# A change to a kernel

A Trainium2 kernel in raw Bass. Each change is traced through the code before it is run; then its result is given, and at the end why.

## The inputs

From the reference program:

~~~python
D_MODEL = 1024
BATCH = 1
SEQ = 256
DEPTH = 2
HEAD_DIM = 64
BLOCK = 128
A_Q_HEADS = 8
A_KV_HEADS = 2
A_GROUP = A_Q_HEADS // A_KV_HEADS
A_WINDOW = 128
B_HEADS = 8
C_HEADS = 16
C_PATTERNS = ((128, 1), (512, 4), (2048, 16))
MEM_LEN = 256
X_HEADS = 4
X_HEAD_DIM = D_MODEL // X_HEADS
D_FF = 2816
RMS_EPS = 1e-6
A_Q_W = A_Q_HEADS * HEAD_DIM
A_KV_W = A_KV_HEADS * HEAD_DIM
B_W = B_HEADS * HEAD_DIM
EVEN_IN = A_Q_W + 2 * A_KV_W + 3 * B_W
EVEN_MIX = A_Q_W + B_W
ODD_IN = 3 * C_HEADS * HEAD_DIM
ODD_MIX = C_HEADS * HEAD_DIM
EPS = 1e-6
A_HEADS = 8
A_DHEAD = 64
A_QK = A_HEADS * 2 * A_DHEAD
A_V = A_HEADS * 2 * A_DHEAD
Q_BLOCK = 128
M_HEADS = 8
M_DQK = 64
M_DV = 128
M_QK = M_HEADS * M_DQK
M_V = M_HEADS * M_DV
CONV_K = 4
CHUNK = 64
F_BIAS_OFFSET = 3.0
FFN_SCALE = 0.5
SPLIT_SIZES = [A_QK, A_QK, A_V, M_QK, M_QK, M_V, M_V, M_HEADS, M_HEADS, 2 * D_MODEL]
SPLIT_IDX = [int(v) for v in np.cumsum(SPLIT_SIZES)[:-1]]
C_IN = int(sum(SPLIT_SIZES))
def setup_inputs(seed=0):
    out = dict(first_inputs(seed))
    for name, value in second_inputs(seed + 1).items():
        if name != "x":
            out[name + "_2"] = value
    return out
def setup_inputs(seed=0):
    import zlib
    import numpy as np
    out = dict(_drawn_inputs(seed))
    spreads = {}
    factors = {'ffn1_norm': 2.839,
     'ev_q_gain': 8.0,
     'ev_k_gain': 8.0,
     'od_q_gain': 8.0,
     'od_k_gain': 8.0,
     'xa_norm': 8.0,
     'xa_mem_norm': 7.409,
     'xa_q_gain': 8.0,
     'xa_k_gain': 8.0,
     'ffn2_norm': 3.619,
     'attn_lam_q1_2': 34.71,
     'conv_b_2': 32.739,
     'igate_b_2': 200.0,
     'gate_b_2': 64.0,
     'ffn2_norm_post_2': 19.989,
     'ev_sinks': 8.0,
     'ffn1_norm_pre_2': 8.0,
     'ffn1_norm_post_2': 8.0,
     'mix_norm_pre_2': 5.994,
     'attn_lam_q2_2': 7.668,
     'attn_lam_k2_2': 8.0,
     'attn_norm_w_2': 8.0,
     'fgate_b_2': 4.374,
     'mlstm_norm_w_2': 8.0,
     'mix_norm_post_2': 8.0,
     'ffn2_norm_pre_2': 5.098}
    for name, (base, spread) in spreads.items():
        noise = np.random.default_rng([zlib.crc32(name.encode()), seed]).standard_normal(out[name].shape)
        drawn = base * np.exp(spread * noise) if base else spread * noise
        out[name] = __import__('jax').numpy.asarray(drawn.astype(out[name].dtype))
    for name, factor in factors.items():
        out[name] = (out[name] * factor).astype(out[name].dtype)
    return out
~~~

## The kernel

This version passes the check below. Parts that the changes do not touch are left out, as marked.

~~~python
import math
from contextlib import ExitStack
import numpy as np
import concourse.bass as bass
from concourse import mybir
F32 = mybir.dt.float32
F32R = mybir.dt.float32r
ALU = mybir.AluOpType
ACT = mybir.ActivationFunctionType
AX = mybir.AxisListType
P = 128
D = 1024
T = 256
C = D // P
# ... lines 15 to 31 left out
def vec_columns():
    at, n = {}, 0
    for name, k in ([(f"ffn{i}", 8) for i in range(8)] + [(f"post{i}", 8) for i in range(4, 8)]
                    + [(f"mix{i}", 8) for i in range(4)] + [(f"mixpost{i}", 8) for i in range(2)]
                    + [(f"xa{i}", 8) for i in range(2)] + [(f"mem{i}", 8) for i in range(2)]
                    + [("evq", 1), ("evk", 1), ("odq", 1), ("odk", 1)]
# ... lines 38 to 86 left out
class Tally:
    def __init__(self):
        self.count = {}
    def next(self, sem, k=1):
        self.count[sem] = self.count.get(sem, 0) + k
        return self.count[sem]
    def so_far(self, sem):
        return self.count.get(sem, 0)
def build(nc, stream_d, x_d, mem_d, vec_d, con_d, biasa_d, biasc_d, heads_d, out_d, stages=STAGES):
    total = sum(TILES[s] for s, _ in stages)
    with ExitStack() as ctx:
        def sb(name, shape, dt=F32):
            return ctx.enter_context(nc.sbuf_tensor(name, shape, dt))
        def sem(name):
            return ctx.enter_context(nc.semaphore(name))
# ... lines 102 to 162 left out
        def gain(name, c=0):
            return vec[:, VEC[name] + c:VEC[name] + c + 1]
        def acc(c):
            return bank[c // 2][:, (c % 2) * T:(c % 2 + 1) * T]
        raw_loaded = [sem(f"raw_loaded{i}") for i in range(RAW)]
        hi_split, lo_split, tile_mm, acc_done = sem("hi_split"), sem("lo_split"), sem("tile_mm"), sem("acc_done")
        gate_read, up_read, first_scaled = sem("gate_read"), sem("up_read"), sem("first_scaled")
        silu_done, hmul_done, hhi_done, hlo_done = sem("silu_done"), sem("hmul_done"), sem("hhi_done"), sem("hlo_done")
        x_ready, sq_made, sq_first, sq_second = sem("x_ready"), sem("sq_made"), sem("sq_first"), sem("sq_second")
        ss_ready, root_ready, rstd_ready = sem("ss_ready"), sem("root_ready"), sem("rstd_ready")
        norm_hi, norm_lo, mem_hi, mem_lo = sem("norm_hi"), sem("norm_lo"), sem("mem_hi"), sem("mem_lo")
        rcol_mm, rcol_ready = sem("rcol_mm"), sem("rcol_ready")
        w_evac, v_ready = sem("w_evac"), sem("v_ready")
        hsq, hss, hroot, hrecip, h_bc, qk_ready = (sem("hsq"), sem("hss"), sem("hroot"), sem("hrecip"), sem("h_bc"),
                                                   sem("qk_ready"))
        wide_added = sem("wide_added")
        s_mm, max_done, exp_done, recip_done = sem("s_mm"), sem("max_done"), sem("exp_done"), sem("recip_done")
        p_ready, a_part, a_ready = sem("p_ready"), sem("a_part"), sem("a_ready")
        tr_done, pt_ready = sem("tr_done"), sem("pt_ready")
        o_done, o_hi, o_lo, o_out = sem("o_done"), sem("o_hi"), sem("o_lo"), sem("o_out")
        zb_mm, bounded, tb_ready, sp_ready = sem("zb_mm"), sem("bounded"), sem("tb_ready"), sem("sp_ready")
        af_mm, ex_ready = sem("af_mm"), sem("ex_ready")
        g_x, g_sp, g_rows, gcol_mm, gcol_ready = (sem("g_x"), sem("g_sp"), sem("g_rows"), sem("gcol_mm"),
                                                  sem("gcol_ready"))
        conv_ready, silu_qk = sem("conv_ready"), sem("silu_qk")
        mb_mm, st_mm, d_ready, wt_ready, eb_ready = (sem("mb_mm"), sem("st_mm"), sem("d_ready"), sem("wt_ready"),
                                                     sem("eb_ready"))
        pm_ready, nd_mm, hm_ready = sem("pm_ready"), sem("nd_mm"), sem("hm_ready")
# ... lines 191 to 196 stand in the diff
        x_loaded = [sem(f"x_loaded{half}") for half in range(2)]
        mem_loaded, bias_loaded = sem("mem_loaded"), sem("bias_loaded")
        act_step, dve_step, pool_step, out_done = sem("act_step"), sem("dve_step"), sem("pool_step"), sem("out_done")
        def groups_of(kind):
            if kind == "even":
                return [dict(maps=[([t], [4], slice(HD * m, HD * m + HD), t + 4 * m) for m in range(2)],
                             outs=[(m, HD * m, HD, HD * m, 0) for m in range(2)], dst=[t]) for t in range(4)]
            if kind == "odd":
                return [dict(maps=[([t], [8 + t], slice(HD * m, HD * m + HD), 2 * t + m) for m in range(2)],
                             outs=[(m, P * t + HD * m, HD, HD * m, 0) for m in range(2)], dst=[t]) for t in range(8)]
# ... lines 207 to 225 left out
        def head_norm_of(name, i, layer):
            if name in ("evq", "odq"):
                return halves, False, [gain(name)] * 2, 1.0, 1
            if name in ("evk", "odk"):
                return halves, False, [gain(name)] * 2, 1.0 / HD, 0
            if name == "xaq":
                return ones, True, [gain(f"xaq{layer}", e) for e in range(2)], 1.0, 2
            if name == "xak":
                return ones, True, [gain(f"xak{layer}", e) for e in range(2)], 1.0 / T, 0
            if name == "diff":
                return ones[:, 0:32], False, [gain(f"diffw{layer}")] * 2, 1.0 / (P * diff_scale(layer) ** 2), 3 + layer
            return ones[:, 0:32], False, [gain(f"lstmw{layer}", 2 * i + e) for e in range(2)], 1.0 / P, 6
        def batch_of(name, i):
            return (0, True) if name in ("evk", "xaq", "xak") else (i % 2, i % 2 == 1)
        def rows_of(name):
            return 32 if name == "evk" else P
        def spread_banks(name, i):
            if (name, i) == ("lstm", 3):
                return (STAT, 0)
            if name in ("diff", "lstm") or (name, i) == ("odk", 3):
                return (STAT, None)
            return (0, 1, 2, 3) if name in ("odq", "odk") and i == 1 else (2, 3)
        def before(kind, layer):
            def hs(name, i, a, b):
                return ("hs", name, i, layer, a, b)
            def hn(name, i, a, b):
                return ("hn", name, i, layer, a, b)
            def w(k, *where):
                return ("w", "a", "x", k, *where)
            def start(*tiles):
                return ("trio", "a", "x", tiles, (T_BANK, 0, 2) if kind == "xa" else None)
            def hb(name, *pairs):
                return ("hb", name, layer, pairs)
            def vh(i, half):
                return ("vh", "a" if kind == "odd" or kind == "even" else "b", "x" if kind in ("odd", "even") else "m", v, i, half)
            if kind == "even":
                return [start(0, 1, 2), w(3, 0), hs("evq", 0, 0, 1), w(4, 1), ("col", "x"), hn("evq", 0, 0, 1),
                        hs("evq", 1, 2, 3), ("mem",), vh(0, 0), hn("evq", 1, 2, 3), hs("evk", 0, 4, 4), vh(0, 1), hn("evk", 0, 4, 4),
                        vh(1, 0), hb("evq", (0, 0, 1), (1, 2, 3)), vh(1, 1), hb("evk", (0, 4, 4)), ("stat", "m"),
                        vh(2, 0), ("col", "m"), ("att",), vh(2, 1)]
            if kind == "odd":
                def q(i):
                    return ("odq", i, 2 * i, 2 * i + 1)
                def k(i):
                    return ("odk", i, 2 * i + 8, 2 * i + 9)
                return [start(0, 1, 2), w(3, 0), hs(*q(0)), w(8, 1), ("col", "x"), w(9), hs(*q(1)), hn(*q(0)), w(10),
                        hn(*q(1)), w(11), hs(*k(0)), w(4), hb("odq", q(0)[1:], q(1)[1:]), hs(*k(1)), w(5), hn(*k(0)),
                        hs(*q(2)), hn(*k(1)), w(6), w(7), hb("odk", k(0)[1:], k(1)[1:]), w(12), ("att",), hs(*q(3)), hn(*q(2)),
                        w(13), hn(*q(3)), w(14), hs(*k(2)), w(15), hb("odq", q(2)[1:], q(3)[1:]), hs(*k(3)), hn(*k(2)), vh(0, 0), hn(*k(3))]
            if kind == "xa":
                def q(i):
                    return ("xaq", i, 8 + 2 * i, 9 + 2 * i)
                def k(i):
                    return ("xak", i, 2 * i, 2 * i + 1)
                def wk(i):
                    return ("w", "b", "m", i)
                return [*(("mh", c, layer) for c in (0, 2, 4, 6)), start(8, 9, 10), w(11, 1), hs(*q(0)), w(12, 3), hs(*q(1)),
                        w(13), hn(*q(0)), w(14), hn(*q(1)), hs(*q(2)), w(15), wk(0), hn(*q(2)),
                        hs(*q(3)), wk(1), wk(2), hn(*q(3)), hs(*k(0)), wk(3), wk(4), hn(*k(0)), hs(*k(1)), wk(5), wk(6),
                        hs(*k(2)), hn(*k(1)), ("att",), wk(7), hs(*k(3)), vh(0, 0), hn(*k(2))]
            return ([start(0, 1, 48), w(2, 0), w(3, 1), ("col", "x")]
                    + [w(k) for k in range(4, 12)] + [("att",)] + [w(k) for k in range(12, 16)] + [("v", "a", "x", v, i) for i in range(4)])
        def between(kind, layer):
            if kind == "even":
                return [[("w", "a", "x", 5 + 2 * g), ("w", "a", "x", 6 + 2 * g)] for g in range(4)]
            if kind == "odd":
                out = [[("vh", "a", "x", v, (g + 1) // 2, (g + 1) % 2)] for g in range(7)] + [[]]
                out[1].insert(0, ("hb", "odk", layer, ((2, 12, 13), (3, 14, 15))))
                return out
            if kind == "xa":
                k3 = ("xak", 3, layer, 6, 7)
                return [[("vh", "b", "m", v, 0, 1), ("hn", *k3)]] + [[("v", "b", "m", v, g)] for g in range(1, 4)]
            rest = [("w", "a", "x", 16 + k) for k in range(8)] + [("v", "a", "x", v2, i) for i in range(4)]
            rest += [("w", "a", "x", 24 + k) for k in range(8)]
            return [rest[2 * g:2 * g + 2] for g in range(4)] + [rest[8 + 3 * g:11 + 3 * g] for g in range(4)]
        def lstm_between(h, layer):
            def diff(kind, i):
                return (kind, "diff", i, layer, 2 * i, 2 * i + 1)
            def long(kind, i):
                return (kind, "lstm", i, layer, 8 + 2 * i, 9 + 2 * i)
            def spread(name, i, first):
                return ("hb", name, layer, ((i, first, first + 1), (i + 1, first + 2, first + 3)))
            w0, w1 = ("w", "a", "x", 32 + 2 * h), ("w", "a", "x", 33 + 2 * h)
            return {0: [w0, diff("hs", 0), w1, diff("hs", 1)],
                    1: [diff("hn", 0), w0, diff("hs", 2), diff("hn", 1), w1, diff("hs", 3)],
                    2: [spread("diff", 0, 0), w0, w1],
                    3: [diff("hn", 2), w0, ("split", 0), ("split", 1), diff("hn", 3), w1],
                    4: [spread("diff", 2, 4), w0, long("hs", 0), w1],
                    5: [("split", 2), ("split", 3), w0, long("hn", 0), long("hs", 1), w1],
                    6: [long("hn", 1), w0, w1, spread("lstm", 0, 8)],
                    7: [w0, long("hs", 2), w1]}[h]
        def projection_between(k, layer):
            def long(kind, i):
                return (kind, "lstm", i, layer, 8 + 2 * i, 9 + 2 * i)
            last = ("hb", "lstm", layer, ((2, 12, 13), (3, 14, 15)))
            return {0: [("gated", 0), long("hn", 2)], 1: [("gated", 1), long("hs", 3)], 2: [long("hn", 3)], 4: [last],
                    5: [("gated", 2)], 6: [("gated", 3)]}.get(k, [])
        def hn_squares(name, g):
            if name in ("diff", "lstm"):
# ... lines 325 to 328 left out
        def _(sp):
            def load(n, slot):
                sp.dma_start(raw[:, slot, :], stream_d[n]).then_inc(raw_loaded[slot], 16)
            for n in range(3):
                load(n, n)
            for half in range(2):
                part = slice(half * C // 2, (half + 1) * C // 2)
                sp.dma_start(x[:, part, :], x_d[:, part, :]).then_inc(x_loaded[half], 16)
            load(3, 3)
            rounds = (total - RAW) // RAW
            with sp.Fori(0, rounds) as i:
                for k in range(RAW):
                    sp.wait_ge(lo_split, i * RAW + (k + 1))
                    load(i * RAW + (RAW + k), k)
# ... lines 343 to 349 stand in the diff
        @blk.tensor
        def _(pe):
            t = Tally()
            at = [0]
            turn = [0]
            last_read = [None, None]
            qk_of = {}
            evac_of = {}
            v_of = {}
            v_out = [None]
# ... lines 360 to 500 left out
            def ffn(k, after_mixer):
# ... lines 502 to 571 left out
                t.next(x_ready, C)
            def unit(kind, *u):
# ... lines 574 to 588 left out
                elif kind == "vh":
                    v_half(u[0], u[4])
                    v_of[u[3]] = t.so_far(v_ready)
                elif kind == "stat":
                    pe.wait_ge(hroot, t.so_far(hroot))
# ... lines 594 to 600 left out
                elif kind == "hn":
                    head_sums(*u)
                elif kind == "hb":
# ... lines 604 to 606 left out
            def head_sums(name, i, layer, a, b):
# ... lines 608 to 615 left out
                if pair == 0:
                    pe.wait_ge(root_ready, t.so_far(root_ready))
                    pe.wait_ge(hroot, t.so_far(hroot))
# ... lines 619 to 624 left out
                else:
                    tiles = range(1 if a == b else 2)
                    outs = [bank[STAT][64 * pair + 32 * e:64 * pair + 32 * e + 32, 0:T] for e in tiles]
                    for e in tiles:
                        last = mm(outs[e], mat, s[:, e, :], True, name != "lstm", True)
                    if name == "lstm":
                        for e in tiles:
                            last = mm(outs[e], mat, den2[:, 2 * i + e, :], False, True, True)
                last.then_inc(hss, 1)
                t.next(hss)
                if last_pair:
                    t.next(hroot)
                if wide:
                    t.next(hrecip)
                    qk_of[a] = qk_of[b] = t.next(qk_ready)
            def head_spread(name, layer, group):
                pe.wait_ge(hrecip, t.next(hrecip))
                r = recip_two[:, (t.so_far(hrecip) - 1) % 2, :]
                pe.wait_ge(qk_ready, t.so_far(qk_ready))
                spread = whole_of if name in ("diff", "lstm") else pairs_of
                outs = [bank[k] for k in spread_banks(name, group[-1][0]) if k is not None]
                if len(outs) == 1:
                    k = turn[0] % 2
                    turn[0] += 1
                    if last_read[k]:
                        pe.wait_ge(*last_read[k])
                    last_read[k] = (qk_ready, t.so_far(qk_ready) + len(group))
                    outs.append(bank[W_BANKS[k]])
                for p, (i, a, b) in enumerate(group):
                    qk_of[a] = qk_of[b] = t.next(qk_ready)
                    if p and len(outs) == 2:
                        pe.wait_ge(h_bc, t.so_far(h_bc))
# ... lines 657 to 662 left out
                if STAT in spread_banks(name, group[-1][0]):
                    stat_read[0] = t.so_far(qk_ready)
            def attention(kind, layer):
# ... lines 666 to 689 left out
                def values(g):
# ... lines 691 to 693 left out
                    if g == 0:
                        pe.wait_ge(hroot, t.so_far(hroot))
# ... lines 696 to 807 left out
            def lstm(layer):
# ... lines 809 to 811 left out
                pe.wait_ge(hroot, t.so_far(hroot))
# ... lines 813 to 853 left out
            def tail(buf, ready, read_by=x_ready):
# ... lines 855 to 857 left out
            def tail_part(tile, hi, lo, c0, c1):
                if c0 == 0:
                    tail_out[tile] = (w_bank(x_ready, 1) if tile < 2 else bank[TAIL_BANK], at[0] % RING)
                    t.next(x_ready, int(tile >= 2))
# ... lines 862 to 871 left out
            def mixer(kind, layer):
# ... lines 873 to 895 left out
                if kind != "mix":
# ... lines 897 to 899 left out
                    for _ in range(C - 3):
                        w_next("b", x_ready)
# ... lines 902 to 904 left out
                lstm(layer)
# ... lines 906 to 917 left out
                t.next(x_ready, C)
# ... lines 919 to 930 left out
        def _(act):
# ... lines 932 to 965 left out
            def high(hi, source, name, c, signal):
                nc.scalar.activation(hi[:, c, :], source, ACT.Copy, scale=gain(name, c)).then_inc(signal, 1)
# ... lines 968 to 972 left out
            def square(c, source):
                nc.scalar.activation(sq[:, c, :], source, ACT.Square).then_inc(sq_made, 1)
            def token_scale(factor, e, following):
                scale = rt[:, 0, 0:T]
                root(scale, factor, e)
                if following:
                    act.wait_ge(root_ready, t.so_far(root_ready))
                    nc.scalar.activation(rt[:, 1, 0:T], scale, ACT.Square, scale=math.sqrt(EPS * D / P))\
                        .then_inc(floor_made, 1)
            def pre_root(out, stat=STAT):
                root(out, 1.0 / D, 6 if rescaled[0] else 0, stat)
            def x_high(name, c):
                act.wait_ge(x_ready, t.next(x_ready))
                if name:
                    high(high_of["a"], x[:, c, :], name, c, norm_hi)
                    square(c, x[:, c, :])
            def ffn(k, following, after_mixer):
                base, n0 = k * FJ, at[0]
                def silu(jj, ready, count):
                    act.wait_ge(ready, count)
                    nc.scalar.activation(sil[:, jj, :], sil[:, jj, :], ACT.Silu).then_inc(silu_done, 1)
                def h_high(jj, J, to=None):
                    act.wait_ge(hmul_done, J + 1)
                    nc.scalar.copy(high_of["b"][:, to or jj, :], hmid[:, jj, :]).then_inc(hhi_done, 1)
                def step(u, n, J, splits, last=False):
                    if splits:
# ... lines 999 to 1031 left out
                if following or k >= 4:
                    warm(ACT.Sqrt)
                if k >= 4:
# ... lines 1035 to 1041 left out
                    token_scale(4.0 / D, 5, following)
                for c in range(C):
                    x_high(following, c)
            def unit(kind, *u):
# ... lines 1046 to 1057 left out
                elif kind in ("v", "vh"):
# ... lines 1059 to 1079 left out
                elif kind == "hs":
# ... lines 1081 to 1083 left out
                elif kind == "hn":
                    head_root(*u)
                elif kind == "hb":
                    name, _, group = u
                    turn[0] += None in spread_banks(name, group[-1][0])
                    for _, a, b in group:
                        qk_of[a] = qk_of[b] = t.next(qk_ready)
                        t.next(h_bc)
                    spread_of.append(t.so_far(h_bc))
# ... lines 1093 to 1101 left out
            def head_squares(name, i, layer, a, b):
# ... lines 1103 to 1106 left out
                if name == "lstm":
                    act.wait_ge(hm_ready, hm_base[0] + 2 * i + 2)
                elif name == "diff":
# ... lines 1110 to 1118 left out
            def head_root(name, i, layer, a, b):
# ... lines 1120 to 1126 left out
                if wide:
                    qk_of[a] = qk_of[b] = t.next(qk_ready)
                    spread_of.append(None)
# ... lines 1130 to 1134 left out
                nc.scalar.activation(rt[0:rows, n % 2, 0:T], bank[STAT][0:rows, 0:T], ACT.Sqrt, bias=eps[0:rows, e:e + 1],
                                     scale=factor).then_inc(hroot, 1)
            def attention(kind, layer):
# ... lines 1138 to 1144 left out
                def exps(g):
                    if g >= 2:
                        act.wait_ge(recip_done, base[recip_done] + g - 1)
                    for m, (_, _, _, head) in enumerate(groups[g]["maps"]):
                        k = 2 * (g % 2) + m
                        act.wait_ge(max_done, base[max_done] + nm * g + m + 1)
                        if kind == "even":
                            nc.scalar.activation(es[:, k, :], nmx[:, k, :], ACT.Exp,
                                                 bias=gain("sinks", head)).then_inc(act_step, 1)
                            t.next(act_step)
                        for b, (lo, hi) in enumerate(spans(kind)):
                            p = score[:, g % 2, m, lo:hi]
                            source, sign = (bank[2 * (g % 2)][:, lo:hi], 1.0) if kind == "xa" else (p, -1.0)
                            last = nc.scalar.activation(p, source, ACT.Exp, bias=nmx[:, k, b:b + 1], scale=sign,
# ... lines 1159 to 1225 left out
            def lstm(layer):
# ... lines 1227 to 1248 left out
            def merge_gates(layer, c0, c1):
                for c in range(c0, c1):
                    nc.scalar.activation(z[:, 32 + c, :], z[:, 32 + c, :], ACT.Sigmoid,
                                         bias=gain(f"gateb{layer}", c)).then_inc(gate_ready, 1)
            def mixer(kind, layer, following):
# ... lines 1254 to 1269 left out
                if kind != "mix":
                    for c in range(C):
# ... lines 1272 to 1274 left out
                        if c:
                            x_high(following, c - 1)
                    turn[0] += C if kind == "even" else C - 1
                    x_high(following, C - 1)
                    return
                lstm(layer)
# ... lines 1281 to 1304 left out
                token_scale(1.0 / D, 0, following)
                for c in range(C):
                    x_high(following, c)
            split_to(3)
            act.wait_ge(dve_step, n_consts)
# ... lines 1310 to 1319 left out
            for (stage, index), following in zip(stages, gains_after(stages)):
                if stage == "ffn":
                    ffn(index, following, previous != "ffn")
                else:
                    mixer(stage, index, following)
# ... lines 1325 to 1327 left out
        def _(dve):
# ... lines 1329 to 1337 left out
            def chain(ins):
                ins.then_inc(dve_step, 1)
                dve.wait_ge(dve_step, t.next(dve_step))
# ... lines 1341 to 1359 left out
            def low(hi, lo, source, name, c, made, signal):
                dve.wait_ge(made, t.next(made))
                nc.vector.scalar_tensor_tensor(lo[:, c, :], source, gain(name, c), hi[:, c, :].bitcast(F32),
                                               ALU.mult, ALU.subtract).then_inc(signal, 1)
            def add_squares():
                base = t.so_far(sq_made)
                t.next(sq_made, C)
                for c in range(C // 2 + 1, C):
                    dve.wait_ge(sq_made, base + c + 1)
                    chain(nc.vector.tensor_tensor(sq[:, C // 2, :], sq[:, C // 2, :], sq[:, c, :], ALU.add))
                dve.wait_ge(sq_first, t.next(sq_first))
                nc.vector.tensor_tensor(sq[:, C // 2, :], sq[:, C // 2, :], sq[:, 0, :], ALU.add).then_inc(sq_second, 1)
# ... lines 1372 to 1376 left out
            def fold_squares():
                dve.wait_ge(sq_made, t.next(sq_made, C))
                for n in (4, 2, 1):
                    chain(nc.vector.tensor_tensor(sq[:, 0:n, :], sq[:, 0:n, :], sq[:, n:2 * n, :], ALU.add))
                dve.wait_ge(floor_made, t.next(floor_made))
                nc.vector.tensor_tensor(sq[:, 0, :], sq[:, 0, :], rt[:, 1, 0:T], ALU.add).then_inc(sq_second, 1)
            def part_of_squares():
                base = t.so_far(sq_made)
                for c in range(1, C - 2):
                    dve.wait_ge(sq_made, base + c + 1)
                    ins = nc.vector.tensor_tensor(sq[:, 0, :], sq[:, 0, :], sq[:, c, :], ALU.add)
# ... lines 1388 to 1392 left out
            def restore_x():
                for c in range(C):
                    ins = nc.vector.tensor_tensor(x[:, c, :], x[:, c, :], rstd["m"][:, :], ALU.mult)
                    if c < C - 1:
                        ins.then_inc(dve_step, 1)
                        t.next(dve_step)
                chain(ins)
            def residual(c, source, factor):
                nc.vector.scalar_tensor_tensor(x[:, c, :], source, factor, x[:, c, :], ALU.mult, ALU.add)\
                    .then_inc(x_ready, 1)
            def last_norm(source, name):
                r = rt[:, 0, 0:T]
                factors(r)
                temp = z[:, 16:24, :]
# ... lines 1407 to 1421 stand in the diff
                temp = z[:, 16:24, :]
                def scaled(c):
                    if c == 0 or not shared and c < C:
                        chain(nc.vector.tensor_tensor(temp[:, c, :], x[:, c, :], rt[:, 0, 0:T], ALU.mult))
                def add(c):
                    if c and shared:
                        dve.wait_ge(x_scaled, t.next(x_scaled))
                    nc.vector.scalar_tensor_tensor(x[:, c, :], source(c), gain(name, c), temp[:, c, :], ALU.mult, ALU.add)\
                        .then_inc(x_ready, 1)
                scaled(0)
                add(0)
                for c in range(C):
                    scaled(c + 1)
                    if c + 1 < C:
                        add(c + 1)
                    x_low(following, c, fold_squares)
            def ffn(k, following, after_mixer):
                base, n0 = k * FJ, at[0]
                r = rstd["x"][:, :]
                def gate_scale(j, n):
                    dve.wait_ge(tile_mm, n + 1)
                    nc.vector.tensor_tensor(sil[:, j % 2, :], gate_up_of(j, after_mixer)[0][:, 0:T], r, ALU.mult)\
                        .then_inc(gate_read, 1)
                def up_scale(j, n):
                    dve.wait_ge(tile_mm, n + 1)
                    nc.vector.tensor_tensor(hmid[:, j % 2, :], gate_up_of(j, after_mixer)[1][:, 0:T], r, ALU.mult)\
                        .then_inc(up_read, 1)
                def raw_copy(out, source, n, signal):
                    dve.wait_ge(tile_mm, n + 1)
                    nc.vector.tensor_copy(out, source).then_inc(signal, 1)
                def rescale(part, signal, count):
                    dve.wait_ge(signal, count)
                    nc.vector.tensor_tensor(part, part, r, ALU.mult).then_inc(first_scaled, 1)
                def product(jj, J, ready=up_read, count=None):
                    dve.wait_ge(ready, count or J + 1)
                    dve.wait_ge(silu_done, J + 1)
                    nc.vector.tensor_tensor(hmid[:, jj, :], sil[:, jj, :], hmid[:, jj, :], ALU.mult)\
# ... lines 1459 to 1510 left out
                if k >= 4:
                    part_of_squares()
                    if following:
                        post_norm(acc, f"post{k}", following, True)
                    else:
                        last_norm(acc, f"post{k}")
                else:
                    for c in range(C):
# ... lines 1519 to 1523 left out
                        x_low(following, c - 1)
                    x_low(following, C - 1)
                t.next(acc_done, 3)
                t.next(x_ready, C)
            def unit(kind, *u):
                if kind == "w":
# ... lines 1530 to 1532 left out
                    if tile in stick_queries:
                        nc.vector.scalar_tensor_tensor(z[:, tile, :], out[:, 0:T], HD ** -0.5, rstd[norm][:, :],
                                                       ALU.mult, ALU.mult).then_inc(w_evac, 1)
                    else:
                        nc.vector.tensor_tensor(z[:, tile, :], out[:, 0:T], rstd[norm][:, :], ALU.mult).then_inc(w_evac, 1)
# ... lines 1538 to 1540 left out
                elif kind == "trio":
# ... lines 1542 to 1549 left out
                    for i, tile in enumerate(tiles):
                        if i == 2:
                            next_tile()
                        nc.vector.tensor_tensor(z[:, tile, :], outs[i][:, 0:T], rstd[norm][:, :], ALU.mult).then_inc(w_evac, 1)
# ... lines 1554 to 1561 left out
                elif kind == "vh":
# ... lines 1563 to 1574 left out
                elif kind == "hn":
                    head_reciprocal(*u)
                elif kind == "hb":
# ... lines 1578 to 1588 left out
            def head_reciprocal(name, i, layer, a, b):
                if not batch_of(name, i)[1]:
                    return
                dve.wait_ge(hroot, t.next(hroot))
                r = rt[0:rows_of(name), batch_count[0] % 2, 0:T]
                batch_count[0] += 1
                if name not in ("xaq", "xak"):
# ... lines 1596 to 1599 left out
                    nc.vector.scalar_tensor_tensor(both, both.bitcast(F32), odd_rows[0:rows, :], r, ALU.mult, ALU.add)\
# ... lines 1601 to 1607 left out
                nc.vector.scalar_tensor_tensor(z[:, a, :], z[:, a, :], gains[0], r, ALU.mult, ALU.mult).then_inc(dve_step, 1)
                t.next(dve_step)
                nc.vector.scalar_tensor_tensor(z[:, b, :], z[:, b, :], gains[1], r, ALU.mult, ALU.mult).then_inc(qk_ready, 1)
                t.next(qk_ready)
            def head_scale(name, layer, group):
                outs = [bank[k] for k in spread_banks(name, group[-1][0]) if k is not None]
                if len(outs) == 1:
                    outs.append(bank[W_BANKS[turn[0] % 2]])
                    turn[0] += 1
                dve.wait_ge(h_bc, t.next(h_bc, len(group)))
                for p, (i, a, b) in enumerate(group):
                    gains = head_norm_of(name, i, layer)[2]
                    for e, tile in enumerate((a,) if a == b else (a, b)):
                        r = outs[2 * p + e][:, 0:T] if len(outs) == 4 else outs[e][:, p * T:(p + 1) * T]
                        last = nc.vector.scalar_tensor_tensor(z[:, tile, :], z[:, tile, :], gains[e], r, ALU.mult, ALU.mult)
                        if e == 0 and a != b:
                            last.then_inc(dve_step, 1)
                            t.next(dve_step)
                    last.then_inc(qk_ready, 1)
                    t.next(qk_ready)
            def attention(kind, layer):
# ... lines 1629 to 1634 left out
                def biased(g):
                    for m, (_, _, _, head) in enumerate(groups[g]["maps"]):
# ... lines 1637 to 1639 left out
                        if kind == "xa":
                            chain(nc.vector.tensor_reduce(mx[:, k, :], src.rearrange("p (b n) -> p b n", b=2), AX.X, ALU.max))
                            nc.vector.tensor_scalar(nmx[:, k, :], mx[:, k, :], -1.0, None, ALU.mult).then_inc(max_done, 1)
# ... lines 1643 to 1645 left out
                        for b, (lo, hi) in enumerate(spans(kind)):
                            last = nc.vector.tensor_tensor_reduce(
                                score[:, g % 2, m, lo:hi], src[:, lo:hi], bias_of(kind, head)[:, lo:hi],
                                -(HD ** -0.5) if kind == "mix" else -1.0,
                                nsink[:, head:head + 1] if kind == "even" else -FAR, ALU.add, ALU.min, nmx[:, k, b:b + 1])
                            if b == 0:
                                last.then_inc(dve_step, 1)
                                t.next(dve_step)
                        last.then_inc(max_done, 1)
                def reciprocals(g):
# ... lines 1656 to 1658 left out
                    if kind == "even":
                        chain(nc.vector.tensor_tensor(sums, sums, es[:, k:k + nm, :], ALU.add))
                    last = nc.vector.reciprocal(out, sums)
                    if kind == "mix":
                        chain(last)
                        last = nc.vector.tensor_scalar(rr[:, k + 1, :], rr[:, k + 1, :], lam[:, 5:6], None, ALU.mult)
                    last.then_inc(recip_done, 1)
                def combine(g):
                    dve.wait_ge(a_part, base[a_part] + g + 1)
                    dve.wait_ge(recip_done, base[recip_done] + g + 1)
                    for b, (lo, hi) in enumerate(spans(kind)):
                        p0, p1 = (score[:, g % 2, m, lo:hi] for m in range(2))
                        last = nc.vector.scalar_tensor_tensor(p0, p0, rr[:, 2 * (g % 2), b:b + 1], p1, ALU.mult, ALU.add)
                        if b == 0:
                            last.then_inc(dve_step, 1)
                            t.next(dve_step)
# ... lines 1675 to 1718 left out
            def gates(layer, step):
                xf, e, g, m = hmid[0:8, 0, :], hmid[0:8, 1, :], sil[0:8, 0, :], sil[0:8, 1, :]
                if step == 0:
# ... lines 1722 to 1726 left out
                    nc.vector.tensor_scalar(xf, xf, vec[0:8, VEC[f"fb{layer}"]:VEC[f"fb{layer}"] + 1], -1.0,
                                            ALU.add, ALU.mult).then_inc(g_x, 1)
                elif step == 1:
                    dve.wait_ge(g_sp, t.next(g_sp))
                    dve.wait_ge(con_loaded, 32)
                    chain(nc.vector.scalar_tensor_tensor(e, xf, 0.0, e, ALU.max, ALU.add))
                    chain(nc.vector.tensor_tensor_scan(xf, con[0:8, CON['ones']:CON['ones'] + T], e, 0.0, ALU.mult, ALU.add))
                    chain(nc.vector.scalar_tensor_tensor(g, z[0:8, 48, :],
                                                         vec[0:8, VEC[f"ib{layer}"]:VEC[f"ib{layer}"] + 1],
                                                         xf, ALU.add, ALU.add))
# ... lines 1737 to 1740 left out
                else:
                    hi, lo = xf.bitcast(F32R), z[0:8, 48, :]
                    for source, at_m in ((m, 0), (e, 64)):
                        chain(nc.vector.tensor_copy(hi, source))
                        chain(nc.vector.tensor_copy(rows_two[at_m:at_m + 8, :], xf))
                        chain(minus(lo, source, hi))
# ... lines 1747 to 1750 left out
            def lambda_sums(layer):
                first = VEC[f"lam{layer}"]
                for i in range(2):
                    q = vec[:, first + 128 * i:first + 128 * i + HD]
                    k = vec[:, first + 128 * i + HD:first + 128 * i + 2 * HD]
                    chain(nc.vector.tensor_tensor(lamt[:, :], q, k, ALU.mult))
                    last = nc.vector.tensor_reduce(lam[:, i:i + 1], lamt[:, :], AX.X, ALU.add)
# ... lines 1758 to 1760 left out
            def lambda_(layer):
                dve.wait_ge(lam_exp, t.next(lam_exp))
                chain(nc.vector.tensor_tensor(lam[:, 4:5], lam[:, 3:4], lam[:, 2:3], ALU.subtract))
                chain(nc.vector.tensor_scalar(lam[:, 5:6], lam[:, 4:5], -(1.0 - diff_scale(layer)), None, ALU.add))
            def lstm(layer):
# ... lines 1766 to 1768 left out
                def distance(h):
# ... lines 1770 to 1773 left out
                    nc.vector.scalar_tensor_tensor(w[:, 0:T], rows[:, 0:T], gcol[:, h:h + 1], future[:, 0:T],
                                                   ALU.subtract, ALU.add).then_inc(dve_step, 1)
                    t.next(dve_step)
                    nc.vector.scalar_tensor_tensor(w[:, T:T + P], rows[:, P:T], gcol[:, 8 + h:9 + h], future[:, T:T + P],
                                                   ALU.subtract, ALU.add).then_inc(d_ready, 1)
                def result(h):
# ... lines 1780 to 1782 left out
                    chain(nc.vector.scalar_tensor_tensor(e, nd[:, T:2 * T], -1.0, e, ALU.mult, ALU.max))
                    chain(nc.vector.tensor_tensor(e, nd[:, T:2 * T], e, ALU.max))
                    nc.vector.tensor_copy(z[:, 8 + h, :], nd[:, 0:T]).then_inc(dve_step, 1)
                    t.next(dve_step)
                    nc.vector.scalar_tensor_tensor(den2[:, h, :], e, EPS, e, ALU.mult, ALU.mult).then_inc(hm_ready, 1)
                for h in range(8):
# ... lines 1789 to 1792 left out
                    nc.vector.scalar_tensor_tensor(w, bank[2][:, 0:384], HD ** -0.5, w, ALU.mult, ALU.mult)\
# ... lines 1794 to 1802 left out
            def mixer(kind, layer, following):
# ... lines 1804 to 1824 left out
                if kind != "mix":
                    for c in range(C):
# ... lines 1827 to 1831 left out
                        x_low(following, c - 1)
                    x_low(following, C - 1)
                    t.next(x_ready, C)
                    return
                lstm(layer)
                base = t.so_far(gate_ready)
                t.next(gate_ready, 2 * C)
                for k in range(C):
# ... lines 1840 to 1843 left out
                    nc.vector.tensor_tensor(z[:, 16 + k, :], bank[W_BANKS[turn[0] % 2]][:, 0:T], z[:, 32 + k, :],
                                            ALU.mult).then_inc(mrg_ready, 1)
# ... lines 1846 to 1851 left out
                for k in range(C):
# ... lines 1853 to 1855 left out
                    chain(nc.vector.tensor_tensor(z[:, 40 + k, :], bank[W_BANKS[turn[0] % 2]][:, 0:T], z[:, 40 + k, :],
                                                  ALU.mult))
                    turn[0] += 1
                    dve.wait_ge(mrg_ready, first + C)
                    nc.vector.tensor_tensor(z[:, 16 + k, :], z[:, 16 + k, :], z[:, 40 + k, :], ALU.add)\
# ... lines 1861 to 1865 left out
                def square_added(c):
                    dve.wait_ge(sq_made, squares + c + 1)
                    return nc.vector.tensor_tensor(sq[:, 0, :], sq[:, 0, :], sq[:, c, :], ALU.add)
# ... lines 1869 to 1878 left out
                post_norm(lambda c: z[:, 8 + c, :], f"mixpost{layer}", following, False)
                t.next(x_ready, C)
            for k, value in enumerate((EPS, HD * EPS, T * EPS, EPS / diff_scale(0) ** 2, EPS / diff_scale(1) ** 2,
                                       4 * EPS, 1e-30)):
                nc.vector.memset(eps[:, k:k + 1], value).then_inc(dve_step, 1)
            nc.vector.memset(one[:, :], 1.0).then_inc(dve_step, 1)
            t.next(dve_step, n_consts)
# ... lines 1886 to 1891 left out
            nc.vector.tensor_scalar(nsink[:, :], vec[:, VEC["sinks"]:VEC["sinks"] + 8], -1.0, None, ALU.mult).then_inc(dve_step, 1)
            t.next(dve_step)
            split_to(AHEAD)
            previous = "ffn"
            for (stage, index), following in zip(stages, gains_after(stages)):
                if stage == "ffn":
                    ffn(index, following, previous != "ffn")
                else:
                    mixer(stage, index, following)
# ... lines 1901 to 1903 left out
        def _(pool):
# ... lines 1905 to 1911 left out
            def add_squares():
                base = t.so_far(sq_made)
                t.next(sq_made, C)
                for c in range(1, C // 2):
                    pool.wait_ge(sq_made, base + c + 1)
                    ins = nc.gpsimd.tensor_tensor(sq[:, 0, :], sq[:, 0, :], sq[:, c, :], ALU.add)
# ... lines 1918 to 1920 left out
            def unit(kind, *u):
# ... lines 1922 to 1926 left out
                elif kind == "mem":
                    base = t.so_far(sq_made)
                    t.next(sq_made, C)
                    for c in range(1, C):
                        pool.wait_ge(sq_made, base + c + 1)
                        ins = nc.gpsimd.tensor_tensor(sq[:, 0, :], sq[:, 0, :], sq[:, c, :], ALU.add)
# ... lines 1933 to 1935 left out
                elif kind == "hs":
                    g = t.next(hsq) - 1
                    if u[0] in ("xaq", "xak") and u[:2] != ("xak", 3):
                        s = hn_squares(u[0], g)
                        pool.wait_ge(hsq, g + 1)
                        nc.gpsimd.tensor_tensor(s[:, 0, :], s[:, 0, :], s[:, 1, :], ALU.add).then_inc(wide_added, 1)
                elif kind == "hn" and u[0] in ("xaq", "xak"):
                    t.next(qk_ready)
                elif kind == "hb":
                    for _, a, b in u[2]:
                        qk_of[a] = qk_of[b] = t.next(qk_ready)
                elif kind == "gated":
# ... lines 1948 to 1952 left out
                    nc.gpsimd.tensor_tensor(out, out, z[:, 24 + 2 * i:26 + 2 * i, :], ALU.mult).then_inc(ym_ready, 1)
            def conv(layer, c):
                pool.wait_ge(w_evac, evac_of[16 + c])
                src, out = z[:, 16 + c, :], z[:, 32 + c, :]
                tap = lambda k: gain(f"convw{layer}", 8 * k + c)
                term = z[:, 40 + c, :]
                for back in range(4):
                    if back == 0:
                        ins = nc.gpsimd.tensor_scalar(out, src, tap(3), gain(f"convb{layer}", c), ALU.mult, ALU.add)
                    else:
                        chain(nc.gpsimd.tensor_scalar(term[:, back:T], src[:, 0:T - back], tap(3 - back), 1.0,
                                                      ALU.mult, ALU.mult))
                        ins = nc.gpsimd.tensor_tensor(out[:, back:T], out[:, back:T], term[:, back:T], ALU.add)
# ... lines 1966 to 1968 left out
            def attention(kind, layer):
# ... lines 1970 to 1972 left out
                def normalised(g, m):
                    k = 2 * (g % 2) + m
                    for b, (lo, hi) in enumerate(spans(kind)):
                        p = score[:, g % 2, m, lo:hi]
                        last = nc.gpsimd.tensor_scalar(p, p, rr[:, k, b:b + 1], 1.0, ALU.mult, ALU.mult)
# ... lines 1978 to 1995 left out
            def spread(n, pieces, out, source, size, signal):
                for i in range(pieces):
                    pool.wait_ge(tile_mm, n + 8 * i + 1)
                    pool.dma_start(out[:, size * i:size * (i + 1), :], source[:, size * i:size * (i + 1), :])\
# ... lines 2000 to 2008 left out
            for (stage, index), following in zip(stages, gains_after(stages)):
# ... lines 2010 to 2012 left out
                if stage == "ffn" and index == 1:
                    pool.wait_ge(x_ready, t.so_far(x_ready))
# ... lines 2015 to 2023 left out
                        parts["a"], parts["b"] = parts["b"], parts["a"]
                if stage == "mix":
                    for h in range(8):
                        for u in lstm_between(h, index):
                            unit(*u)
                    for k in range(C):
                        for u in projection_between(k, index):
                            unit(*u)
                t.next(x_ready, C)
# ... lines 2033 to 2038 stand in the diff
                elif following:
                    add_squares()
def kernel(**inputs):
    import numpy as _np
    import concourse.bacc as _bacc
    from concourse import mybir as _mybir
    from concourse.bass_utils import run_bass_kernel_spmd as _run
    nc = _bacc.Bacc("TRN2", target_bir_lowering=False, num_devices=1)
    arrays = pack(inputs)
# ... lines 2048 to 2056 left out
def pack(inputs):
# ... lines 2058 to 2124 left out
    for name, u in (("evq", a["ev_q_gain"][0]), ("evk", a["ev_k_gain"][0]), ("odq", a["od_q_gain"][0]),
                    ("odk", a["od_k_gain"][0])):
# ... lines 2127 to 2147 left out
~~~

## The check

Each version is built for the chip and then run in the instruction-level simulator with its race detector on. The run must end, and the outputs must be finite and agree with the reference within bounds. A version can fail by a data race, a semaphore race, a deadlock, NaN or inf, wrong values, a read of memory that it has not written, or a refusal by the build. The simulator fills memory that was never written with NaN and refuses most reads of bytes that still belong to an earlier tile. The race detector takes semaphore waits and drains, with what follows from them, as order. Queue order serves between TensorE's matmuls and transposes, except in the row-tile case below; on another engine it does not order a compute instruction's write after an earlier compute instruction's read, whatever the distance. It also counts as data races, when nothing orders them, two engines on one PSUM bank and 32-partition quadrant, reads included; two matmuls from different row tiles of one tiling mode into one bank and quadrant; and two Pool instructions in which different Q7 cores both read or both write the same 16 partitions, the cores being counted from each operand's start partition. A wait on an engine's compute instruction covers its earlier compute instructions. Most reads of SBUF or PSUM bytes last written under another tensor's name are refused, padding included.

## Change 1, to the kernel above

~~~diff
--- before.py
+++ after.py
@@ -191,6 +191,7 @@
         mo_ready, ym_ready, lam_sum, lam_exp = sem("mo_ready"), sem("ym_ready"), sem("lam_sum"), sem("lam_exp")
         sp_hi, sp_lo, gate_ready, mrg_ready = sem("sp_hi"), sem("sp_lo"), sem("gate_ready"), sem("mrg_ready")
         y_ready, floor_made = sem("y_ready"), sem("floor_made")
+        y_scaled, x_summed = sem("y_scaled"), sem("x_summed")
         x_scaled, filled = sem("x_scaled"), sem("filled")
         gain_loaded, par_loaded, con_loaded = sem("gain_loaded"), sem("par_loaded"), sem("con_loaded")
         heads_loaded = sem("heads_loaded")
@@ -343,7 +344,10 @@
             for n in range(RAW + rounds * RAW, total):
                 sp.wait_ge(lo_split, n - RAW + 1)
                 load(n, n % RAW)
-            for c in range(C):
+            for c in range(C - 3, C):
+                sp.wait_ge(x_summed, c - C + 4)
+                sp.dma_start(out_d[:, c, :], x[:, c, :]).then_inc(out_done, 16)
+            for c in range(C - 3):
                 sp.wait_ge(x_ready, x_updates - C + c + 1)
                 sp.dma_start(out_d[:, c, :], x[:, c, :]).then_inc(out_done, 16)
             sp.wait_ge(out_done, 16 * C)
@@ -1407,15 +1411,17 @@
                 def add(c):
                     dve.wait_ge(dve_step, base + c + 1)
                     nc.vector.tensor_tensor(x[:, c, :], temp[:, c, :], x[:, c, :], ALU.add).then_inc(x_ready, 1)
+                def scaled(c):
+                    return nc.vector.scalar_tensor_tensor(temp[:, c, :], source(c), gain(name, c), r, ALU.mult, ALU.mult)
                 t.next(sq_made, C)
                 base = t.so_far(dve_step)
-                t.next(dve_step, C)
-                for c in range(C + 1):
-                    if c < C:
-                        nc.vector.scalar_tensor_tensor(temp[:, c, :], source(c), gain(name, c), r, ALU.mult, ALU.mult)\
-                            .then_inc(dve_step, 1)
-                    if c:
-                        add(c - 1)
+                t.next(dve_step, C - 3)
+                for c in range(3):
+                    scaled(C - 3 + c).then_inc(y_scaled, 1)
+                for c in range(C - 3):
+                    scaled(c).then_inc(dve_step, 1)
+                for c in range(C - 3):
+                    add(c)
             def post_norm(source, name, following, shared):
                 t.next(sq_made, C)
                 dve.wait_ge(root_ready, t.next(root_ready))
@@ -2033,6 +2039,11 @@
                 t.next(root_ready, 2 if stage == "even" else 1)
                 if has_post(stage, index):
                     t.next(sq_made, 2 * C if following else C)
+                    if not following:
+                        for c in range(3):
+                            pool.wait_ge(y_scaled, c + 1)
+                            out = x[:, C - 3 + c, :]
+                            nc.gpsimd.tensor_tensor(out, z[:, 16 + C - 3 + c, :], out, ALU.add).then_inc(x_summed, 1)
                     pool.wait_ge(root_ready, t.next(root_ready))
                     for c in range(1, C if following and stage == "ffn" else 0):
                         nc.gpsimd.tensor_tensor(z[:, 16 + c, :], x[:, c, :], rt[:, 0, 0:T], ALU.mult).then_inc(x_scaled, 1)
~~~

### Trace

1. The hunks in order:
   - Hunk 1 adds two semaphores, `y_scaled` and `x_summed`.
   - Hunk 2 makes SP store chunks 5, 6, 7 of `x` first, behind `x_summed`, and then chunks 0 to 4 behind `x_ready`.
   - Hunk 3, in `last_norm` on VectorE, scales chunks 5 to 7 first with increments of `y_scaled`. It then scales 0 to 4 on `dve_step` and adds only 0 to 4. Buffers are `temp = z[:, 16:24, :]`, `x`, `r`, and the PSUM accumulators.
   - Hunk 4 makes Pool, in the stage that has a post norm and no `following`, add z tiles 21 to 23 into `x` chunks 5 to 7 and increment `x_summed`. This sits ahead of its `root_ready` wait.

2. Semaphore budget. The printed names come to roughly a hundred with the two new ones. The Trainium skill's overview gives 256 per NeuronCore. Closed.

3. Store counts. With C = 8, `range(C - 3, C)` gives c = 5, 6, 7, and `c - C + 4` gives 1, 2, 3. Pool increments `x_summed` for its c = 0, 1, 2, which are chunks 5, 6, 7. `range(C - 3)` gives 0 to 4. In all, 3 + 5 = 8 DMAs each raise `out_done` by 16, so the final wait for 128 is reached. Only that full total is waited for, so sharing one semaphore between DMAs leaves no ambiguous intermediate wait.

4. Does the smaller number of `x_ready` increments starve SP? Before the last norm the count is `x_updates - 8`. VectorE now adds chunks 0 to 4, bringing it to `x_updates - 3`. SP waits for `x_updates - 8 + c + 1`: `x_updates - 7` for c = 0, `x_updates - 5` for c = 2, `x_updates - 3` for c = 4. All are reached, and each value belongs to the add of that chunk. The `t.next(x_ready, C)` tallies in the last stage of VectorE and Pool overstate by three, but no later stage follows that would wait on them.

5. `dve_step` by hand. `base` is read before the loops, and `t.next(dve_step, C - 3)` adds 5. The three early scalings raise only `y_scaled`. Then `scaled(0)` to `scaled(4)` give base + 1 to base + 5. `add(0)` waits base + 1, `add(2)` base + 3, `add(4)` base + 5. Each add thus waits for the instruction that wrote its `temp` chunk. Grouping the adds after all the scalings does not alter these values, and the tally equals the real increments.

6. Is `r` or a PSUM source read too early when chunk 5 goes first? `factors(r)` stands before all scalings, and the old loop's first scaling followed it with no extra wait. The old waits inside the loop concerned only VectorE's own `dve_step`, so chunk 5 loses no cross-engine wait by moving ahead. The body of `factors` is left out. `r` is one factor covering every chunk, and the printed `part_of_squares` call precedes `last_norm`. Accumulator chunks 5 to 7 sit in banks 2 and 3. They are still read by VectorE alone in this phase, because Pool takes only the SBUF product. The operand kinds of the scaling are unchanged: one PSUM tensor, a [P, 1] gain and SBUF `r`.

7. Does Pool read the right bytes, already written? VectorE writes `temp[:, 5]`, which is `z[:, 21]`. Pool reads `z[:, 16 + C - 3 + c, :]`, which is 21, 22, 23 for c = 0, 1, 2. It waits `y_scaled >= c + 1`, that is 1, 2, 3. VectorE alone increments this semaphore, once per scaling in that order. Name, tile and count agree.

8. Can Pool's write to `x[:, 5..7]` race with an earlier access of `x`?
   - VectorE's earlier writes and reads of these chunks (`post_norm` adds, `low` and `restore_x` among them) precede the scaling, so the `y_scaled` wait covers them.
   - ScalarE reads `x` in `high` and `square` when preparing the stage. VectorE's `low` waits for the high part, and `fold_squares` waits for all `sq_made` counts. These are ordered into VectorE's later scaling and therefore into Pool.
   - Pool itself reads `x` in an earlier shared post norm. Queue order alone would not protect that write after read. VectorE's `add(c)` waits `x_scaled` after each such read, and `y_scaled` comes later on VectorE, which carries the order back to Pool.

9. Do the final readers and writers overlap? VectorE adds touch `x` chunks 0 to 4 and `temp` 0 to 4; Pool touches `x` 5 to 7 and z 21 to 23. These are disjoint. SP reads chunk 5 after `x_summed` 1, which is attached to Pool's add and so fires on completion. Nothing writes these chunks afterwards.

10. Pool rules. Both inputs and the output are fp32 SBUF tiles starting at partition 0, so each Q7 core keeps its own 16 partitions. The in-place form writes the same elements it reads. The Trainium skill's GPSIMD page says consecutive Pool instructions are no barrier between cores; the three adds share neither chunks nor cross-core partitions. No PSUM operand is involved. Contention with VectorE for the shared port costs time only.

11. Could Pool's new wait close a cycle? `y_scaled` depends on VectorE passing `factors`. In this branch the printed Pool work after the adds is the `root_ready` wait, and then `range(1, 0)`, an empty loop. No `x_scaled` is produced there, and `add_squares` is reached only when `following` is set. VectorE's last norm needs nothing printed from Pool after this point. By the time `y_scaled` is up, the later `root_ready` wait asks only for ScalarE's root, which does not depend on Pool's adds. `not following` with a post norm holds only for the final ffn, where `last_norm` is the function chosen, so both sides run the same three items once.

12. Values. The old result was `source * gain * r + x`; Pool computes the same fp32 sum for three chunks. The riskiest new access is Pool's write of `x[:, 5..7]` against older readers. It is closed by `pool.wait_ge(y_scaled, c + 1)` together with VectorE's own earlier waits. No fault has been found, so the forecast is a pass, with the unseen body of `factors` as the small remainder.

Verdict before the run: it passes the check (chance of passing: 93 in 100).

### Result

The version deadlocked.

~~~text
DeadlockException: Deadlock detected!
simulate(): machine quiescent with 5 timeline(s) still parked — deadlock:
  The program has branches, so an instruction said to be still to come may never run.
  Core 0: ACT is stuck at I-17919 (EventSemaphore): x_ready (Sem115) is 109 and must be >= 110. Everything found on this core that adds to it has run; DVE I-23479 (TensorTensor, kernel.py:1413) is the last in program order.
  Core 0: PL is stuck at I-24053 (EventSemaphore, just after kernel.py:2046): barrier_Pool_Activation_PE_DVE_SP_gather (Sem96) is 3 and must be >= 4. ACT I-24044 (Drain) would add 1, but comes 2 instructions after I-17919, where ACT is stuck.
  Core 0: DVE is stuck at I-24049 (EventSemaphore, just after kernel.py:1413): barrier_Pool_Activation_PE_DVE_SP_release (Sem97) is 0 and must be >= 1. PL I-24054 (EventSemaphore) would add 4, but comes 1 instruction after I-24053, where PL is stuck.
  Core 0: SP is stuck at I-24051 (EventSemaphore, just after kernel.py:352): barrier_Pool_Activation_PE_DVE_SP_release (Sem97) is 0 and must be >= 1. PL I-24054 (EventSemaphore) would add 4, but comes 1 instruction after I-24053, where PL is stuck.
  Core 0: PE is stuck at I-24047 (EventSemaphore, just after kernel.py:374): barrier_Pool_Activation_PE_DVE_SP_release (Sem97) is 0 and must be >= 1. PL I-24054 (EventSemaphore) would add 4, but comes 1 instruction after I-24053, where PL is stuck.
~~~

## Trying a fix

ACT is stuck because x_ready is 109 and must be at least 110. DVE I-23479, at kernel.py:1413, is the last add that raises it. Before the change, VectorE raised x_ready C = 8 times in last_norm, from 104 to 112. Now `for c in range(C - 3): add(c)` stops at 109, since Pool raises x_summed for the other three chunks. ScalarE's ffn still ends with eight x_high(following, c) calls, and x_high waits on x_ready before it tests `if name:`. Its sixth call asks for 110. Step 4 checked SP, VectorE and Pool but missed ScalarE. The PL, DVE, SP and PE rows are only the closing barrier behind ACT. A repair must remove the three unreachable waits. Without a name x_high touches no data, so its wait belongs under `if name:`; the tally can stay.

~~~diff
--- before.py
+++ after.py
@@ -987,6 +987,7 @@
                 root(out, 1.0 / D, 6 if rescaled[0] else 0, stat)
             def x_high(name, c):
-                act.wait_ge(x_ready, t.next(x_ready))
+                count = t.next(x_ready)
                 if name:
+                    act.wait_ge(x_ready, count)
                     high(high_of["a"], x[:, c, :], name, c, norm_hi)
                     square(c, x[:, c, :])
~~~

With no following gain, ScalarE issues no wait on x_ready and reaches the closing barrier. Every call with a name keeps the same wait and count. The dropped waits guarded no access, and SP still waits for all eight chunks through x_ready and x_summed. The message shows the other four engines already at the barrier, so another starved count is unlikely. What remains is a race or value fault in left-out lines that the deadlock hid. Chance of passing: 94 in 100.

The patched version passed the check.

The pass confirms that the starved ScalarE waits were the whole fault under this check; the patched version was not run on a chip. The patch cures it, keeps change 1 whole and adds no order. The cause says that a repair "must remove the three unreachable waits". That is not the only way: three more increments of `x_ready`, ordered after VectorE's five adds, would also supply the count. Ordered only after Pool's adds, they could let SP's waits for chunks 0 to 4 pass before VectorE has added those chunks.

## Why change 1 failed

The deciding rule is that a wait for at least a count needs that many increments, whether or not work follows it. It comes from the code and the message. Before the change `last_norm` raised `x_ready` once for each of the C chunks, which met even the waits that guarded nothing. A chip would hang too (not run): the Trainium skill's page on debugging hangs lists unsatisfiable semaphore waits as a cause.

The trace in hindsight. Step 4 went wrong. It recounted `x_ready` for SP and then said of the VectorE and Pool tallies that "no later stage follows that would wait on them". It never listed the other waiters inside the last stage itself. ScalarE is one: the loop over `x_high` follows `token_scale(4.0 / D, 5, following)`, and in the failing version its wait stands before `if name:`, so an empty `following` does not skip it. Eight waits against five increments could have been counted from the printed lines.

Step 11 repeated the omission. It looked for a cycle through Pool and VectorE, but a starved wait needs no cycle. Step 8 did visit ScalarE's reads of `x`, yet only as a race question and not for its waits. Step 12 therefore ranked a write-after-read hazard as the riskiest place. The SP counts in steps 3 and 4 hold, and the patched version leaves them as they are.

To carry over. When a change moves increments off a semaphore, list every engine that waits on it, including waits placed before a guard that skips the work, and compare each one's highest wait value with the new total.
